# A change to a kernel

A Trainium2 kernel in Tile. Each change is traced through the code before it is run; then its result is given, and at the end why.

## The reference

~~~python
import math
import jax, jax.numpy as jnp
from jax import lax
import numpy as np
D_MODEL = 1024
BATCH = 1
SEQ = 1024
DEPTH = 1
CHUNK = 64
Q_BLOCK = 128
CONV_WIDTH = D_MODEL // 2
CONV_K = 3
DA_HEADS = 4
DA_HEAD_DIM = 64
DA_V_DIM = 2 * DA_HEAD_DIM
DA_QK_WIDTH = 2 * DA_HEADS * DA_HEAD_DIM
DA_V_WIDTH = DA_HEADS * DA_V_DIM
D_FF = 2816
ROPE_THETA = 10000.0
NORM_EPS = 1e-6
LAMBDA_STD = 0.1
IN_SPLITS = [CONV_WIDTH, CONV_WIDTH, CONV_WIDTH, DA_QK_WIDTH, DA_QK_WIDTH, DA_V_WIDTH, D_MODEL, D_MODEL]
IN_WIDTH = sum(IN_SPLITS)
kernel_name = "hybrid_conv_diffattn_macaron_block"
def rms_norm(x, g):
    xf = x.astype(jnp.float32)
    y = xf * lax.rsqrt(jnp.mean(xf * xf, axis=-1, keepdims=True) + NORM_EPS)
    return (y * g.astype(jnp.float32)).astype(x.dtype)
def swiglu(x, w_gate, w_up, w_down):
    return (jax.nn.silu(x @ w_gate) * (x @ w_up)) @ w_down
def rope_tables(seq, dim):
    inv_freq = 1.0 / (ROPE_THETA ** (jnp.arange(0, dim, 2, dtype=jnp.float32) / dim))
    ang = jnp.arange(seq, dtype=jnp.float32)[:, None] * inv_freq[None, :]
    return jnp.cos(ang)[:, None, :], jnp.sin(ang)[:, None, :]
def apply_rope(x, cos, sin):
    xf = x.astype(jnp.float32)
    x1, x2 = jnp.split(xf, 2, axis=-1)
    out = jnp.concatenate([x1 * cos - x2 * sin, x2 * cos + x1 * sin], axis=-1)
    return out.astype(x.dtype)
def short_gated_conv(xc, b_gate, c_gate, conv_w):
    z = c_gate * xc
    rhs = conv_w[:, None, :].astype(z.dtype)
    zc = lax.conv_general_dilated(z, rhs, window_strides=(1,), padding=[(CONV_K - 1, 0)],
                                  dimension_numbers=('NWC', 'WIO', 'NWC'),
                                  feature_group_count=z.shape[-1])
    return b_gate * zc
def diff_attention(q, k, v, lam):
    bsz, seq = q.shape[0], q.shape[1]
    nb = seq // Q_BLOCK
    scale = 1.0 / math.sqrt(DA_HEAD_DIM)
    k_chunk = jnp.arange(seq) // CHUNK
    qb = q.reshape(bsz, nb, Q_BLOCK, 2 * DA_HEADS, DA_HEAD_DIM).transpose(1, 0, 2, 3, 4)
    def block(args):
        q_blk, blk_idx = args
        s = jnp.einsum('bqhd,bkhd->bhqk', q_blk, k).astype(jnp.float32) * scale
        q_chunk = (blk_idx * Q_BLOCK + jnp.arange(Q_BLOCK)) // CHUNK
        mask = k_chunk[None, :] <= q_chunk[:, None]
        s = jnp.where(mask[None, None], s, -jnp.inf)
        p = jax.nn.softmax(s, axis=-1).reshape(bsz, DA_HEADS, 2, Q_BLOCK, seq)
        a = p[:, :, 0] - lam * p[:, :, 1]
        return jnp.einsum('bhqk,bkhe->bqhe', a.astype(v.dtype), v)
    o = lax.map(block, (qb, jnp.arange(nb)))
    return o.transpose(1, 0, 2, 3, 4).reshape(bsz, seq, DA_HEADS, DA_V_DIM)
def setup_inputs(seed: int = 0) -> dict:
    key = jax.random.key(seed)
    ks = jax.random.split(key, 24)
    f32 = jnp.float32
    def w(k, shape, fan_in):
        return jax.random.normal(k, shape, f32) * (fan_in ** -0.5)
    def gain(k, shape):
        return 1.0 + 0.02 * jax.random.normal(k, shape, f32)
    L = DEPTH
    return {
        "x": jax.random.normal(ks[0], (BATCH, SEQ, D_MODEL), f32),
        "norm_ffn1": gain(ks[1], (L, D_MODEL)),
        "ffn1_gate": w(ks[2], (L, D_MODEL, D_FF), D_MODEL),
        "ffn1_up": w(ks[3], (L, D_MODEL, D_FF), D_MODEL),
        "ffn1_down": w(ks[4], (L, D_FF, D_MODEL), D_FF),
        "norm_mix": gain(ks[5], (L, D_MODEL)),
        "w_in": w(ks[6], (L, D_MODEL, IN_WIDTH), D_MODEL),
        "b_gate": 0.01 * jax.random.normal(ks[7], (L, 2 * D_MODEL), f32),
        "conv_w": w(ks[8], (L, CONV_K, CONV_WIDTH), CONV_K),
        "w_conv_out": w(ks[9], (L, CONV_WIDTH, D_MODEL), CONV_WIDTH),
        "lambda_q1": LAMBDA_STD * jax.random.normal(ks[10], (L, DA_HEAD_DIM), f32),
        "lambda_k1": LAMBDA_STD * jax.random.normal(ks[11], (L, DA_HEAD_DIM), f32),
        "lambda_q2": LAMBDA_STD * jax.random.normal(ks[12], (L, DA_HEAD_DIM), f32),
        "lambda_k2": LAMBDA_STD * jax.random.normal(ks[13], (L, DA_HEAD_DIM), f32),
        "subln_g": gain(ks[14], (L, DA_V_DIM)),
        "w_attn_out": w(ks[15], (L, DA_V_WIDTH, D_MODEL), DA_V_WIDTH),
        "w_o": w(ks[16], (L, D_MODEL, D_MODEL), D_MODEL),
        "norm_ffn2": gain(ks[17], (L, D_MODEL)),
        "ffn2_gate": w(ks[18], (L, D_MODEL, D_FF), D_MODEL),
        "ffn2_up": w(ks[19], (L, D_MODEL, D_FF), D_MODEL),
        "ffn2_down": w(ks[20], (L, D_FF, D_MODEL), D_FF),
        "norm_final": gain(ks[21], (D_MODEL,)),
    }
def reference(x, norm_ffn1, ffn1_gate, ffn1_up, ffn1_down, norm_mix, w_in, b_gate, conv_w,
              w_conv_out, lambda_q1, lambda_k1, lambda_q2, lambda_k2, subln_g, w_attn_out, w_o,
              norm_ffn2, ffn2_gate, ffn2_up, ffn2_down, norm_final):
    bsz, seq, _ = x.shape
    cos, sin = rope_tables(seq, DA_HEAD_DIM)
    split_pts = list(np.cumsum(IN_SPLITS)[:-1])
    h = x
    for l in range(DEPTH):
        h = h + 0.5 * swiglu(rms_norm(h, norm_ffn1[l]), ffn1_gate[l], ffn1_up[l], ffn1_down[l])
        u = rms_norm(h, norm_mix[l])
        proj = u @ w_in[l]
        xc, bg, cg, q, k, v, g_conv, g_attn = jnp.split(proj, split_pts, axis=-1)
        y_conv = short_gated_conv(xc, bg, cg, conv_w[l]) @ w_conv_out[l]
        q = apply_rope(q.reshape(bsz, seq, 2 * DA_HEADS, DA_HEAD_DIM), cos, sin)
        k = apply_rope(k.reshape(bsz, seq, 2 * DA_HEADS, DA_HEAD_DIM), cos, sin)
        v = v.reshape(bsz, seq, DA_HEADS, DA_V_DIM)
        lambda_init = 0.8 - 0.6 * math.exp(-0.3 * l)
        lam = (jnp.exp(jnp.sum(lambda_q1[l].astype(jnp.float32) * lambda_k1[l].astype(jnp.float32)))
               - jnp.exp(jnp.sum(lambda_q2[l].astype(jnp.float32) * lambda_k2[l].astype(jnp.float32)))
               + lambda_init)
        o = diff_attention(q, k, v, lam)
        o = rms_norm(o, subln_g[l]) * (1.0 - lambda_init)
        y_attn = o.reshape(bsz, seq, DA_V_WIDTH) @ w_attn_out[l]
        g_conv = jax.nn.sigmoid(g_conv + b_gate[l, :D_MODEL])
        g_attn = jax.nn.sigmoid(g_attn + b_gate[l, D_MODEL:])
        h = h + (g_conv * y_conv + g_attn * y_attn) @ w_o[l]
        h = h + 0.5 * swiglu(rms_norm(h, norm_ffn2[l]), ffn2_gate[l], ffn2_up[l], ffn2_down[l])
    return rms_norm(h, norm_final)
_drawn_inputs = setup_inputs
def setup_inputs(seed=0):
    import zlib
    import numpy as np
    out = dict(_drawn_inputs(seed))
    spreads = {}
    factors = {'norm_ffn1': 4.77,
     'b_gate': 26.346,
     'lambda_q1': 200.0,
     'subln_g': 41.768,
     'norm_ffn2': 21.657,
     'norm_final': 20.915,
     'lambda_q2': 43.28,
     'lambda_k2': 8.0}
    for name, (base, spread) in spreads.items():
        noise = np.random.default_rng([zlib.crc32(name.encode()), seed]).standard_normal(out[name].shape)
        drawn = base * np.exp(spread * noise) if base else spread * noise
        out[name] = __import__('jax').numpy.asarray(drawn.astype(out[name].dtype))
    for name, factor in factors.items():
        out[name] = (out[name] * factor).astype(out[name].dtype)
    return out
~~~

## The kernel

This version passes the check below. Parts that the changes do not touch are left out, as marked.

~~~python
import math
from collections import deque
from contextlib import ExitStack
import numpy as np
import concourse.bass as bass
import concourse.tile as tile
from concourse import mybir
from concourse._compat import with_exitstack
from concourse.masks import make_identity
F32 = mybir.dt.float32
F32R = mybir.dt.float32r
AF = mybir.ActivationFunctionType
ALU = mybir.AluOpType
AX = mybir.AxisListType
P = 128
SEQ = 1024
TH = 512
D = 1024
DFF = 2816
NFP = DFF // 256
NWP = 20
EPS = 1e-6
HEADS = 4
LAM_INIT = 0.8 - 0.6 * math.exp(-0.3 * 0)
NEG_BIG = -1.5e38
C_G1, C_GM, C_G2, C_GF = 0, 8, 16, 24
C_BG = 32
C_CW = 48
C_SUB = 60
C_N = 61
SCHEME = {
# ... lines 32 to 39 left out
ORDER_PAIR = (2, 4, 5, 3, 1, 7, 6)
ORDER_RES = (5, 3, 1, 7, 4, 2, 6)
class Blocks:
    def __init__(self, k, nk):
        self.k, self.nk = k, nk
        self.q = [[None, None], [None, None]]
        self.made = {}
        self.left = {}
    def tiles(self, i):
        k = self.k
        if i not in self.made:
            self.made[i] = (k.t("Q", [P, self.nk, TH], F32R), k.t("Q", [P, self.nk, TH], F32R))
        hi, lo = self.made[i]
        def one(c):
            k.combo(SCHEME[i][1], lambda kk, t: self.q[kk][t][:, c, :], hi[:, c], lo[:, c], k.b_hi_act, k.b_lo_pool, "b")
        return [lambda c=c: one(c) for c in range(self.nk)]
    def plan(self, i):
        if i in self.left or i in self.made:
            return
        self.left[i] = deque()
        def first():
            self.left[i].extend(self.tiles(i))
        self.left[i].append(None)
        def step():
            l = self.left[i]
            if not l:
                return
            if l[0] is None:
                l.popleft()
                first()
            l.popleft()()
        for _ in range(self.nk):
            self.k.bg.append(step)
        self.step = step
    def get(self, i):
        if i not in self.left and i not in self.made:
            self.plan(i)
        l = self.left[i]
        if l and l[0] is None:
            l.popleft()
            l.extend(self.tiles(i))
        while l:
            l.popleft()()
        return self.made[i]
class K:
    BUFS = {"Q": 18, "A": 4, "F": 4, "C": 10, "Sa": 2, "Sb": 2}
    AHEAD = 4
    BG = 4
    HP = 400
# ... lines 89 to 92 left out
    def __init__(self, ctx, tc, io):
        self.tc = tc
        self.nc = tc.nc
        self.io = io
        self.n = 0
        ep = lambda **kw: ctx.enter_context(tc.tile_pool(**kw))
        self.sb = ep(name="sb", bufs=1)
        self.psum = ep(name="psum", bufs=1, space=bass.MemoryType.PSUM)
        self.dram = ep(name="dram", bufs=1, space=bass.MemoryType.DRAM)
        self.acc = {}
        self.queue = deque()
        self.bg = deque()
        self.rot = self.na = 0
        self.half = None
    def t(self, tag, shape, dtype=F32, bufs=None):
        self.n += 1
        return self.sb.tile(shape, dtype, tag=tag, name=f"{tag}_{self.n}", bufs=bufs or self.BUFS.get(tag, 1))
    def C(self, dtype=F32):
        return self.t("C", [P, TH], dtype)
    PS_BUFS = {"ps": 2, "sc": 2, "ot": 1, "at": 1}
    def ps(self, tag="ps"):
        self.n += 1
        w = SEQ if tag == "sc" else TH
        return self.psum.tile([P, w], F32, tag=tag, name=f"{tag}_{self.n}", bufs=self.PS_BUFS[tag])
    def psd(self):
        kind = ("ps", "sc", "half", "at", "ot", "sc", "half", "ps")[self.rot % 8]
        self.rot += 1
        if kind == "half":
            return self.half
        r = self.ps(kind)
        if kind == "sc":
            self.half = r[:, TH:]
            return r[:, :TH]
        return r
    def dt(self, name, shape):
        return self.dram.tile(shape, F32, tag=name, name=name)
    def submit(self, prep, run):
        self.queue.append((run, prep()))
        if len(self.queue) > self.AHEAD:
            self.step()
    def step(self):
        run, a = self.queue.popleft()
        run(a)
    def flush(self):
        while self.queue:
            self.step()
        self.rot, self.half = 0, None
    def background(self, n=None):
        for _ in range(min(len(self.bg), n or self.BG)):
            self.bg.popleft()()
    def share(self, key, frac):
        a = self.acc.get(key, 0.0) + frac
        hit = a >= 1.0 - 1e-9
        self.acc[key] = a - 1.0 if hit else a
        return hit
    def tt(self, out, a, b, op, pool=0.0, key="tt"):
        e = self.nc.gpsimd if self.share(key, pool) else self.nc.vector
        e.tensor_tensor(out, a, b, op)
    def split(self, src, hi, lo, hi_act=1.0, lo_pool=0.0, key="s"):
        if self.share(key + "h", hi_act):
            self.nc.scalar.copy(hi, src)
        else:
            self.nc.vector.tensor_copy(hi, src)
        self.tt(lo, src, hi.bitcast(F32), ALU.subtract, lo_pool, key + "l")
    def combo(self, terms, get, hi, lo, hi_act, lo_pool, key):
        a = get(terms[0][0], terms[0][1])
        if len(terms) == 2:
# ... lines 160 to 165 left out
            if len(a.shape) == 3:
                s = s.rearrange("p (a b) -> p a b", b=a.shape[2])
            self.tt(s, a, b, ALU.add if terms[1][2] > 0 else ALU.subtract, self.add_pool, "add")
            a = s
        self.split(a, hi, lo, hi_act, lo_pool, key)
    def make_a(self, i, get, nk):
        self.na += 1
        o = self.t("AF"[self.na % 2], [P, 2, nk, P], F32R)
        self.combo(SCHEME[i][0], get, o[:, 0], o[:, 1], 1.0, self.lo_pool, "a")
        return o
    def mm3(self, ps, a, b, nk):
        hi, lo = b
        mm = self.nc.tensor.matmul
        for k in range(nk):
            mm(ps, a[:, 0, k], hi[:, k], start=k == 0, stop=False)
            mm(ps, a[:, 0, k], lo[:, k], start=False, stop=False)
            mm(ps, a[:, 1, k], hi[:, k], start=False, stop=k == nk - 1)
    def load_raw(self, src):
        r = self.t("Q", [P, 2, 8, P])
        self.nc.sync.dma_start(r, src)
        return r
    def plain_jobs(self, raws, H, dones, evac):
        made, acc = {}, {}
        def job(x, o, t, kk, n):
            def prep():
                if t == 0:
                    self.na += 1
                    a = made[x, o, kk] = self.t("AF"[self.na % 2], [P, 2, 4, P], F32R)
                    self.split(raws[x][:, o, 4 * kk : 4 * kk + 4, :], a[:, 0], a[:, 1], 1.0, 0.5, "pa")
                return made[x, o, kk]
            def run(a):
                hi, lo = H(kk, t)
                if n == 0:
                    acc[x, o, t] = self.psd()
                ps = acc[x, o, t]
                mm = self.nc.tensor.matmul
                for q in range(4):
                    mm(ps, a[:, 0, q], hi[:, q], start=n == 0 and q == 0, stop=False)
                    mm(ps, a[:, 0, q], lo[:, q], start=False, stop=False)
                    mm(ps, a[:, 1, q], hi[:, q], start=False, stop=n == 1 and q == 3)
                self.background()
                if n == 1:
# ... lines 208 to 210 left out
            return prep, run
        return [job(x, o, t, kk, n) for t in range(2) for n, kk in enumerate((0, 1)) for x in range(len(raws)) for o in range(2)]
    def pair_jobs(self, raw, B, done, order=ORDER_PAIR):
        nc = self.nc
# ... lines 215 to 218 left out
        def job(n, i):
            def prep():
                return self.make_a(i, lambda o, k: raw[:, o, 4 * k : 4 * k + 4, :], 4)
            def run(a):
# ... lines 223 to 228 left out
                for (o, t, s) in SCHEME[i][2]:
                    if (o, t) not in C:
                        C[o, t] = self.C()
                        if s > 0:
                            nc.scalar.copy(C[o, t], ps)
                        else:
                            nc.scalar.mul(C[o, t], ps, -1.0)
                    else:
                        nc.vector.tensor_tensor(C[o, t], C[o, t], ps, ALU.add if s > 0 else ALU.subtract)
                    left[o, t] -= 1
                    if left[o, t] == 0:
                        done(o, t, C[o, t])
            return prep, run
        return [job(n, i) for n, i in enumerate(order)]
    def two(self, a, b, first):
        if first:
            return [a[0], b[0], a[1], b[1]] + a[2:] + b[2:]
        return [x for ab in zip(a, b) for x in ab]
    def res_chunk(self, B, Wq, h, nk, scale, done=None, pre=None):
        nc = self.nc
        last = {}
        for i in ORDER_RES:
            for (o, t, s) in SCHEME[i][2]:
                last[o, t] = i
        def job(n, i, j):
            def prep():
                if n == 0 and j == 0:
                    B.get(i)
                if j == 0 and n + 1 < 7:
                    B.plan(ORDER_RES[n + 1])
                return self.make_a(i, lambda o, k: Wq[o][k][:, :nk, j * P : (j + 1) * P], nk)
            def run(a):
                b = B.get(i)
                ps = self.psd()
                self.mm3(ps, a, b, nk)
                self.background(2 if done is None else None)
                for (o, t, s) in SCHEME[i][2]:
                    hs = h[o][t][:, j, :]
                    nc.vector.scalar_tensor_tensor(hs, ps, scale * s, hs, ALU.mult, ALU.add)
                    if done is not None and last[o, t] == i:
                        done(o, t, j)
            return prep, run
        for n, i in enumerate(ORDER_RES):
            if n == 4 and pre is not None:
                pre()
            for j in range(4):
                self.submit(*job(n, i, j))
    def rstd(self, ps, n, width, light=False):
        nc = self.nc
        y = self.C()[:, :width]
        v = self.C()[:, :width]
        nc.scalar.activation(y, ps, AF.Abs_reciprocal_sqrt, bias=self.eps, scale=1.0 / n)
        nc.vector.tensor_scalar(v, ps, 0.5 / n, 0.5 * EPS, ALU.mult, ALU.add)
        a = self.C()[:, :width]
        if light:
            nc.scalar.activation(a, y, AF.Square)
            nc.gpsimd.tensor_tensor(v, a, v, ALU.mult)
        else:
            nc.vector.tensor_tensor(a, y, y, ALU.mult)
            nc.vector.tensor_tensor(v, a, v, ALU.mult)
        nc.vector.scalar_tensor_tensor(a, v, -1.5, y, ALU.add, ALU.mult)
        return a
    def setup(self):
        nc = self.nc
        self.cst = self.t("cst", [P, C_N])
        nc.sync.dma_start(self.cst, self.io["consts"])
        self.ones = self.t("ones", [P, P])
        nc.vector.memset(self.ones, 1.0)
        self.eps = self.t("eps", [P, 1])
        nc.vector.memset(self.eps, EPS)
        self.ng = self.t("ng", [P, 32])
        nc.vector.tensor_scalar(self.ng, self.cst[:, 0:32], -1.0, None, ALU.mult)
    def ffn_loads(self, wg, wu):
        return [self.load_raw(wg[0]), self.load_raw(wu[0])]
    def ffn_in(self, raws, B, wg, wu, gd, plain=None):
        nc = self.nc
        for j in range(NFP):
            rg, ru = raws
            G = {}
            def gate_done(o, t, c, G=G):
                G[o, t] = c
                nc.scalar.activation(c, c, AF.Silu)
            def up_done(o, t, c, G=G, j=j):
                g = G[o, t]
                self.tt(g, g, c, ALU.mult, 0.75, "gu")
                nc.sync.dma_start(gd[o][t][:, j, :], g)
            if j == 0 and plain is not None:
                jobs = self.plain_jobs((rg, ru), plain[0], (gate_done, up_done), plain[1])
            else:
                jobs = self.two(self.pair_jobs(rg, B, gate_done), self.pair_jobs(ru, B, up_done), False)
            for n, (p, r) in enumerate(jobs):
                if n == 2 and j + 1 < NFP:
                    raws = [self.load_raw(wg[j + 1]), self.load_raw(wu[j + 1])]
                self.submit(p, r)
    CH = ((0, 4), (4, 8), (8, 11))
    def ffn_out(self, hsrc, gd, wd, done, pre=None):
        nc = self.nc
        h = [[None, None], [None, None]]
        for c, (j0, j1) in enumerate(self.CH):
            nk = j1 - j0
            B = Blocks(self, nk)
            Wq = [[None, None], [None, None]]
            for i in ORDER_RES:
                for (k, t, s) in SCHEME[i][1]:
                    if B.q[k][t] is None:
                        B.q[k][t] = self.t("Q", [P, nk, TH])
                        nc.sync.dma_start(B.q[k][t], gd[k][t][:, j0:j1, :])
                for (o, k, s) in SCHEME[i][0]:
                    if Wq[o][k] is None:
                        Wq[o][k] = self.t("Q", [P, nk, TH])
                        nc.sync.dma_start(Wq[o][k], wd[k, o, :, j0:j1, :])
                for (o, t, s) in SCHEME[i][2]:
                    if h[o][t] is None:
                        h[o][t] = self.t("Q", [P, 4, TH])
                        nc.sync.dma_start(h[o][t], hsrc[o][t])
            if c == len(self.CH) - 1:
                done.h = h
                self.res_chunk(B, Wq, h, nk, 0.5, done, pre)
            else:
                self.res_chunk(B, Wq, h, nk, 0.5)
    def load_h(self, src):
        h = [[None, None], [None, None]]
        for t in range(2):
            for o in range(2):
                h[o][t] = self.t("Q", [P, 4, TH])
                self.nc.sync.dma_start(h[o][t], src[o][t])
        return h
class Finish:
    def __init__(self, k, gcol, spill):
        self.k, self.gcol, self.spill = k, gcol, spill
        self.h = None
        self.st, self.cnt = {}, {0: 0, 1: 0}
        self.B = Blocks(k, 4)
    def __call__(self, o, t, j):
        k, nc = self.k, self.k.nc
        src = self.h[o][t][:, j, :]
        sq = k.C()
        nc.scalar.activation(sq, src, AF.Square)
        if t not in self.st:
            self.st[t] = sq
        else:
            k.tt(self.st[t], self.st[t], sq, ALU.add)
        if self.B.q[o][t] is None:
            self.B.q[o][t] = k.t("Q", [P, 4, TH])
        c = self.gcol + 4 * o + j
        nc.scalar.activation(self.B.q[o][t][:, j, :], src, AF.Copy, scale=k.ng[:, c : c + 1])
        if self.spill is not None and j == 3:
            nc.sync.dma_start(self.spill[o][t], self.h[o][t])
        self.cnt[t] += 1
        if self.cnt[t] == 8:
            k.bg.append(lambda: self.scale(t))
            for a in range(2):
                for b in range(4):
                    k.bg.append(lambda a=a, b=b: self.apply(t, a, b))
            self.after(t)
    def scale(self, t):
        k = self.k
        ps = k.psd()
        with k.tc.high_priority(offset=k.HP):
            k.nc.tensor.matmul(ps, k.ones, self.st[t], start=True, stop=True)
            self.r = k.rstd(ps, D, TH)
    def apply(self, t, a, b):
        u = self.B.q[a][t][:, b, :]
        with self.k.tc.high_priority(offset=self.k.HP):
            self.k.tt(u, u, self.r, ALU.mult, 0.35, "u")
    def after(self, t):
        for i in (2, 4) if t == 0 else (5,):
            self.B.plan(i)
class Start:
    def __init__(self, k, x, wg, wu):
        nc = k.nc
        self.k = k
        self.h = [[k.t("Q", [P, 4, TH]) for _ in range(2)] for _ in range(2)]
        self.raws = [k.t("Q", [P, 2, 8, P]) for _ in range(2)]
        self.r, self.s = {}, {}
        self.B = Blocks(k, 4)
        self.B.q = self.h
        for t in range(2):
            for o in range(2):
                for j in (0, 2):
                    nc.sync.dma_start(self.h[o][t][:, j : j + 2], x[o][t][:, j : j + 2])
                    if t == 0:
                        q = 4 * o + 0
                        if j == 0:
                            nc.sync.dma_start(self.raws[0][:, 0, q : q + 4], wg[:, 0, q : q + 4])
                if t == 0:
                    nc.sync.dma_start(self.raws[0][:, 1, q : q + 4], wg[:, 1, q : q + 4])
                    nc.sync.dma_start(self.raws[1][:, :, q : q + 4], wu[:, :, q : q + 4])
    def gain(self, o, j):
        return self.k.ng[:, C_G1 + 4 * o + j : C_G1 + 4 * o + j + 1]
    def operand(self, o, t):
        k, nc = self.k, self.k.nc
        if (o, t) not in self.s:
            hi, lo = self.s[o, t] = k.t("Q", [P, 4, TH], F32R), k.t("Q", [P, 4, TH], F32R)
            for j in range(4):
                src = self.h[o][t][:, j]
                nc.scalar.activation(hi[:, j], src, AF.Copy, scale=self.gain(o, j))
                nc.vector.scalar_tensor_tensor(lo[:, j], src, self.gain(o, j), hi[:, j].bitcast(F32), ALU.mult, ALU.subtract)
            if o == 1:
                self.norm(t)
        return self.s[o, t]
    def norm(self, t):
        k, nc = self.k, self.k.nc
        st = {}
        def square(o, j):
            sq = k.C()
            nc.scalar.activation(sq, self.h[o][t][:, j], AF.Square)
            if not st:
                st[0] = sq
            else:
                k.tt(st[0], st[0], sq, ALU.add, 1.0, "st")
        for o in range(2):
            for j in range(4):
                square(o, j)
        ps = k.psd()
        nc.tensor.matmul(ps, k.ones, st[0], start=True, stop=True)
        self.r[t] = k.rstd(ps, D, TH)
        def apply(o, j):
            u = self.h[o][t][:, j]
            nc.vector.scalar_tensor_tensor(u, u, self.gain(o, j), self.r[t], ALU.mult, ALU.mult)
        for o in range(2):
            for j in range(4):
                k.bg.append(lambda o=o, j=j: apply(o, j))
        for i in (2, 4) if t == 0 else (5,):
            self.B.plan(i)
    def evac(self, c, ps, t):
        self.k.nc.vector.tensor_tensor(c, ps, self.r[t], ALU.mult)
class FinishMix(Finish):
    def __init__(self, k, gcol, spill):
        super().__init__(k, gcol, spill)
        self.ud = {x: k.dt(f"ud{x[0]}{x[1]}", [P, 4, TH]) for x in ((0, 1), (1, 0))}
    def apply(self, t, a, b):
        super().apply(t, a, b)
        if a != t:
            self.k.nc.sync.dma_start(self.ud[a, t][:, b, :], self.B.q[a][t][:, b, :])
class FinishOut(Finish):
    def apply(self, t, a, b):
        super().apply(t, a, b)
        self.k.nc.sync.dma_start(self.k.io["out"][a, t, :, b, :], self.B.q[a][t][:, b, :])
    def after(self, t):
        pass
class Mixer:
    def __init__(self, k):
        self.k = k
        d = k.dt
        self.qk = {(w, p): d(f"qk{w}{p}", [4, 64, SEQ]) for w in "qk" for p in range(2)}
        self.vd = [d(f"vd{h}", [P, SEQ]) for h in range(HEADS)]
        self.yd = [[d(f"yd{a}{t}", [P, 2, TH]) for t in range(2)] for a in range(2)]
        self.od = [[d(f"od{a}{t}", [P, 2, TH]) for t in range(2)] for a in range(2)]
        self.gd = [[d(f"gd{w}{j}", [P, 4, TH]) for j in range(4)] for w in range(2)]
        self.zd = [d(f"zd{j}", [P, SEQ]) for j in range(4)]
    def constants(self):
        k, nc = self.k, self.k.nc
        self.ident = k.t("ident", [P, P])
        make_identity(nc, self.ident)
        mm = k.C()
        nc.gpsimd.memset(mm[:, 0:192], 0.0)
        nc.gpsimd.memset(mm[0:1, 0:64], 1.0)
        nc.gpsimd.memset(mm[0:1, 128:192], NEG_BIG)
        self.mask = k.t("msk", [P, 192], F32R)
        nc.vector.tensor_copy(self.mask, mm[:, 0:192])
        lam = k.C()
        lv = k.C()[:, 0:256]
        nc.sync.dma_start(lv, k.io["lambdas"])
        nc.vector.tensor_tensor(lam[:, 0:64], lv[:, 0:64], lv[:, 64:128], ALU.mult)
        nc.vector.tensor_tensor(lam[:, 64:128], lv[:, 128:192], lv[:, 192:256], ALU.mult)
        ls = k.t("lams", [P, 4])
        nc.vector.tensor_reduce(ls[:, 0:2], lam[:, 0:128].rearrange("p (a b) -> p a b", b=64), AX.X, ALU.add)
        nc.scalar.activation(ls[:, 2:4], ls[:, 0:2], AF.Exp)
        self.nlam = k.t("nlam", [P, 1])
        nc.vector.tensor_tensor(self.nlam, ls[:, 3:4], ls[:, 2:3], ALU.subtract)
        nc.vector.tensor_scalar(self.nlam, self.nlam, LAM_INIT, None, ALU.subtract)
        self.gsub = k.t("gsub", [P, 1])
        nc.vector.tensor_scalar(self.gsub, k.cst[:, C_SUB : C_SUB + 1], -(1.0 - LAM_INIT), None, ALU.mult)
    def rope_done(self, which, p):
        k, nc = self.k, self.k.nc
        X = {}
        def done(o, t, c):
            X[o, t] = c
            if (1 - o, t) not in X:
                return
            x1, x2 = X[0, t], X[1, t]
            cos, sin = self.cs[:, 0, t * TH : (t + 1) * TH], self.cs[:, 1, t * TH : (t + 1) * TH]
            b, d = k.C(), k.C()
            tt = lambda *a: k.tt(*a, 0.5, "rope")
            tt(b, x2, sin, ALU.mult)
            tt(d, x1, sin, ALU.mult)
            tt(x1, x1, cos, ALU.mult)
            tt(x2, x2, cos, ALU.mult)
            tt(x1, x1, b, ALU.subtract)
            tt(x2, x2, d, ALU.add)
            dst = self.qk[which, p]
            for hh, x in ((0, x1), (1, x2)):
                for c4 in range(4):
                    nc.sync.dma_start(dst[c4, 32 * hh : 32 * hh + 32, t * TH : (t + 1) * TH], x[32 * c4 : 32 * c4 + 32, :])
        return done
    def v_done(self, p):
        def done(o, t, c):
            self.k.nc.sync.dma_start(self.vd[2 * p + o][:, t * TH : (t + 1) * TH], c)
        return done
    def conv_done(self, j):
        k, nc = self.k, self.k.nc
        X, Z = {}, {}
        def done(o, t, c):
            X[o, t] = c
            if (1 - o, t) not in X:
                return
            z = Z[t] = k.t("C", [P, TH + 2])
            k.tt(z[:, 2:], X[1, t], X[0, t], ALU.mult, 1.0, "z")
            if len(Z) < 2:
                return
            nc.gpsimd.memset(Z[0][:, 0:2], 0.0)
            nc.vector.tensor_copy(Z[1][:, 0:2], Z[0][:, TH:])
            w = lambda a: k.cst[:, C_CW + 3 * j + a : C_CW + 3 * j + a + 1]
            for th in range(2):
                zc, z = X[0, th], Z[th]
                nc.scalar.mul(zc, z[:, 2:], w(2))
                nc.vector.scalar_tensor_tensor(zc, z[:, 1 : TH + 1], w(1), zc, ALU.mult, ALU.add)
                nc.vector.scalar_tensor_tensor(zc, z[:, 0:TH], w(0), zc, ALU.mult, ALU.add)
                nc.sync.dma_start(self.zd[j][:, th * TH : (th + 1) * TH], zc)
        return done
    def bg_done(self, jp):
        k, nc = self.k, self.k.nc
        def done(o, t, c):
            zc = k.C()
            nc.sync.dma_start(zc, self.zd[2 * jp + o][:, t * TH : (t + 1) * TH])
            k.tt(c, c, zc, ALU.mult, 1.0, "bg")
            nc.sync.dma_start(self.yd[jp][t][:, o, :], c)
        return done
    def gate_bias(self, w, j, o):
        c = C_BG + 8 * w + j + 4 * o
        return self.k.cst[:, c : c + 1]
    def gate_done(self, w, j):
        k, nc = self.k, self.k.nc
        def done(o, t, c):
            if w == 0:
                nc.scalar.activation(c, c, AF.Sigmoid, bias=self.gate_bias(w, j, o))
            nc.sync.dma_start(self.gd[w][j][:, 2 * o + t, :], c)
        return done
    PAIRS = ([("k", 0), ("q", 0), ("v", 0), ("k", 1), ("q", 1), ("v", 1)]
             + [("c", 0), ("c", 1), ("b", 0), ("c", 2), ("c", 3), ("b", 1)]
             + [("g", 0, j) for j in range(4)] + [("g", 1, j) for j in range(4)])
    def loads(self):
        k = self.k
        r = [k.load_raw(k.io["w_in"][0]), k.load_raw(k.io["w_in"][1])]
        self.cs = k.t("Q", [P, 2, SEQ])
        k.nc.sync.dma_start(self.cs, k.io["rope"])
        return r
    def jobs(self, idx, raw, B):
        pr = self.PAIRS[idx]
        done = {"k": lambda: self.rope_done("k", pr[1]), "q": lambda: self.rope_done("q", pr[1]),
                "v": lambda: self.v_done(pr[1]), "c": lambda: self.conv_done(pr[1]),
                "b": lambda: self.bg_done(pr[1]), "g": lambda: self.gate_done(pr[1], pr[2])}[pr[0]]()
        return self.k.pair_jobs(raw, B, done)
    def head(self, h):
        k, nc = self.k, self.k.nc
        p, c0 = h // 2, 2 * (h % 2)
        kst = k.t("Q", [P, 2, SEQ], F32R)
        v = k.t("Q", [P, 2, 8, P], F32R)
        self.kv[h] = (kst, v)
        for s in range(2):
            kds = []
            for a in range(2):
                kd = k.C()
                for r in range(2):
                    nc.sync.dma_start(kd[64 * r : 64 * r + 64, :], self.qk["k", p][c0 + s][:, a * TH : (a + 1) * TH])
                kds.append(kd)
            yield
            for a, kd in enumerate(kds):
                ks = kst[:, s, a * TH : (a + 1) * TH]
                nc.scalar.copy(ks, kd)
                nc.gpsimd.tensor_tensor(ks[64:128], kd[64:128], ks[64:128].bitcast(F32), ALU.subtract)
                yield
        vraws = []
        for a in range(2):
            vraws.append(k.C())
            nc.sync.dma_start(vraws[a], self.vd[h][:, a * TH : (a + 1) * TH])
        yield
        for a, vraw in enumerate(vraws):
            tp = k.ps("at")
            for b in range(4):
                nc.tensor.transpose(tp[:, b * P : (b + 1) * P], vraw[:, b * P : (b + 1) * P], self.ident)
            src = tp.rearrange("p (b n) -> p b n", n=P)
            k.split(src, v[:, 0, 4 * a : 4 * a + 4], v[:, 1, 4 * a : 4 * a + 4], 1.0, 0.0, "v")
            yield
    def load_q(self, h, qp):
        k, nc = self.k, self.k.nc
        p, c0 = h // 2, 2 * (h % 2)
        qraw = k.t("C", [P, 2, 256])
        for r in range(2):
            nc.sync.dma_start(qraw[64 * r : 64 * r + 64], self.qk["q", p][c0 : c0 + 2, :, qp * 256 : (qp + 1) * 256].rearrange("s f n -> f s n"))
        qs = self.qs[h, qp] = k.t("A", [P, 2, 2, 256], F32R)
        yield
        nc.scalar.copy(qs[:, 0], qraw)
        nc.gpsimd.tensor_tensor(qs[:, 1], qraw, qs[:, 0].bitcast(F32), ALU.subtract)
    def score(self, h, qp, qb, s):
        k, nc = self.k, self.k.nc
        qs, kst = self.qs[h, qp], self.kv[h][0]
        n = (2 * qp + qb + 1) * P
        sc = k.ps("sc")
        for a in range(0, n, TH):
            w = min(TH, n - a)
            for hl in range(2):
                nc.tensor.matmul(sc[:, a : a + w], qs[:, hl, s, qb * P : (qb + 1) * P], kst[:, s, a : a + w],
                                 start=hl == 0, stop=hl == 1 and a + w < n)
        nc.tensor.matmul(sc[:, n - 64 : n], self.mask[:, 0:128], self.mask[:, 128:192], start=False, stop=True)
        self.sc[h, qp, qb, s] = sc[:, :n]
    def peak(self, h, qp, qb, s):
        k, nc = self.k, self.k.nc
        sc = self.sc[h, qp, qb, s]
        if s == 0:
            self.e[h, qp, qb] = k.t("Q", [P, 2, SEQ]), k.t("sm", [P, 8], bufs=4)
        sm = self.e[h, qp, qb][1]
        nc.vector.tensor_reduce(sm[:, s : s + 1], sc, AX.X, ALU.max)
    def expo(self, h, qp, qb, s):
        k, nc = self.k, self.k.nc
        sc = self.sc.pop((h, qp, qb, s))
        e, sm = self.e[h, qp, qb]
        nc.scalar.mul(sm[:, 2 + s : 3 + s], sm[:, s : s + 1], -0.125)
        nc.scalar.activation(e[:, s, : sc.shape[1]], sc, AF.Exp, bias=sm[:, 2 + s : 3 + s], scale=0.125, accum_out=sm[:, 4 + s : 5 + s])
    def combine(self, h, qp, qb):
        k, nc = self.k, self.k.nc
        e, sm = self.e[h, qp, qb]
        n = (2 * qp + qb + 1) * P
        nc.vector.reciprocal(sm[:, 6:8], sm[:, 4:6])
        nc.vector.tensor_tensor(sm[:, 7:8], sm[:, 7:8], self.nlam, ALU.mult)
        nc.gpsimd.tensor_scalar(e[:, 0, :n], e[:, 0, :n], sm[:, 6:7], 1.0, ALU.mult, ALU.mult)
        nc.vector.scalar_tensor_tensor(e[:, 0, :n], e[:, 1, :n], sm[:, 7:8], e[:, 0, :n], ALU.mult, ALU.add)
    def turn(self, h, qp, i):
        k, nc = self.k, self.k.nc
        if i > qp:
            return
        tp = k.ps("at").rearrange("p (b q n) -> p b q n", b=2, q=2)
        for b in range(2):
            for qb in range(2):
                if not (i == qp and b == 1 and qb == 0):
                    e = self.e[h, qp, qb][0]
                    nc.tensor.transpose(tp[:, b, qb], e[:, 0, (2 * i + b) * P : (2 * i + b + 1) * P], self.ident)
        self.tp[h, qp, i] = tp
    def turned(self, h, qp, i):
# ... lines 669 to 672 left out
        at = self.at[h, qp, i] = k.t("A", [P, 2, 2, 2, P], F32R)
        if i == qp:
            for b in range(2):
                k.split(tp[:, b, b:], at[:, 0, b, b:], at[:, 1, b, b:], 1.0, 0.0, "at")
            for qb in range(2):
                self.e.pop((h, qp, qb))
        else:
            k.split(tp, at[:, 0], at[:, 1], 1.0, 0.0, "at")
    def av(self, h, qp, i):
# ... lines 682 to 684 left out
        at = self.at.pop((h, qp, i))
# ... lines 686 to 689 left out
        for b in range(2):
            f = 1 if i == qp and b == 1 else 0
            for m, (x, y) in enumerate(((0, 0), (0, 1), (1, 0))):
                nc.tensor.matmul(ot[:, f * P :], v[:, x, 2 * i + b], at[:, y, b, f:].rearrange("p q n -> p (q n)"),
                                 start=i == 0 and b == 0 and m == 0, stop=i == qp and b == 1 and m == 2)
    def result(self, h, qp):
        k, nc = self.k, self.k.nc
        osb = k.C()[:, :256]
        nc.scalar.activation(osb, self.ot.pop((h, qp)), AF.Copy)
        q0 = (qp % 2) * 256
        nc.sync.dma_start(self.od[h // 2][qp // 2][:, h % 2, q0 : q0 + 256], osb)
    def attend(self, fill, late):
        self.tp, self.at, self.ot = {}, {}, {}
        units = [(h, qp) for h in range(HEADS) for qp in (range(4) if h % 2 == 0 else range(3, -1, -1))]
        for _ in self.head(0):
            pass
        for _ in self.load_q(*units[0]):
# ... lines 707 to 710 left out
        for n in range(len(units) + 2):
            u = units[n] if n < len(units) else None
            p = units[n - 1] if 0 < n <= len(units) else None
            on = lambda f, x, *a: f(*x, *a) if x is not None else None
            ql = self.load_q(*units[n + 1]) if n + 1 < len(units) else empty
            if n % 4 == 1 and n // 4 + 1 < HEADS:
                nxt = self.head(n // 4 + 1)
            next(nxt, None)
# ... lines 719 to 741 left out
            on(self.expo, u, 1, 0)
            if p is not None and p[1] > 0:
                self.av(*p, 0)
            fill()
# ... lines 746 to 751 left out
            on(self.expo, u, 1, 1)
            if p is not None and p[1] > 1:
                self.av(*p, 1)
            fill()
            on(self.turn, p, 3)
            on(self.turned, p, 3)
            if p is not None and p[1] > 2:
                self.av(*p, 2)
            on(self.combine, u, 1)
# ... lines 761 to 764 left out
    def plain(self, idxs, f):
        k, nc = self.k, self.k.nc
        H = {(0, 0): f.B.get(2), (1, 1): f.B.get(5)}
# ... lines 768 to 776 left out
        def weights(i, o):
            if i not in raw:
                raw[i] = k.load_raw(k.io["w_in"][i])
            r = []
            for kk in range(2):
                a = k.t("F", [P, 2, 4, P], F32R)
                k.split(raw[i][:, o, 4 * kk : 4 * kk + 4, :], a[:, 0], a[:, 1], 1.0, 0.5, "pw")
                r.append(a)
            return r
# ... lines 786 to 788 left out
        for n, (i, o) in enumerate(todo):
            a = ws
            _, w, j = self.PAIRS[i]
            for t in range(2):
                ps = k.ps()
                c = 0
                for kk in range(2) if t == 0 else (1, 0):
                    hi, lo = H[kk, t]
                    for q in range(4):
                        for x, y in ((0, hi), (0, lo), (1, hi)):
                            nc.tensor.matmul(ps, a[kk][:, x, q], y[:, q], start=c == 0, stop=c == 23)
                            c += 1
                        if q == 1 and late is not None:
                            late()
                            late = None
                        if q % 2:
                            yield
                def late(ps=ps, o=o, t=t, w=w, j=j):
                    g = k.C()
                    nc.scalar.copy(g, ps)
                    nc.sync.dma_start(self.gd[w][j][:, 2 * o + t, :], g)
                if t == 0 and n + 1 < len(todo):
                    ws = weights(*todo[n + 1])
                if t == 1 and o == 0 and i + 1 in idxs:
                    raw[i + 1] = k.load_raw(k.io["w_in"][i + 1])
        late()
    def split_y(self, src):
        k = self.k
        r = k.t("Q", [P, 2, 2, TH], F32R)
        for j in range(2):
            k.split(src[:, j], r[:, 0, j], r[:, 1, j], 0.7, 0.4, "y")
        return r
    def merge(self, w, yq, wsrc, m):
        k, nc = self.k, self.k.nc
        def weights(j, o):
            raw = k.t("C", [P, 4, P])
            nc.sync.dma_start(raw, wsrc[j][:, o])
            a = k.t("F", [P, 2, 4, P], F32R)
            k.split(raw, a[:, 0], a[:, 1], 1.0, 0.5, "ma")
            return a
        def gates(j, o, t):
            g = k.C()
            nc.sync.dma_start(g, self.gd[w][j][:, 2 * o + t, :])
            if w == 1:
                nc.scalar.activation(g, g, AF.Sigmoid, bias=self.gate_bias(w, j, o))
            return g
        todo = [(j, o) for j in range(4) for o in range(2)]
        G = 2
        ws = {x: weights(*x) for x in todo[:G]}
        for n in range(0, len(todo), G):
            for t in range(2):
                for i, (j, o) in enumerate(todo[n : n + G]):
                    g = gates(j, o, t)
                    a = ws[j, o] if t == 0 else ws.pop((j, o))
                    ps = k.ps()
                    c = 0
                    for kk in range(4):
                        if c == 6:
                            yield
                        b = yq[kk // 2][t]
                        for x, y in ((0, 0), (0, 1), (1, 0)):
                            nc.tensor.matmul(ps, a[:, x, kk], b[:, y, kk % 2], start=c == 0, stop=c == 11)
                            c += 1
                    if t == 1 and n + G < len(todo):
                        ws[todo[n + G + i]] = weights(*todo[n + G + i])
                    ms = m[o][t][:, j]
                    if w == 0:
                        nc.scalar.copy(ms, ps)
                        nc.gpsimd.tensor_tensor(ms, ms, g, ALU.mult)
                    else:
                        nc.vector.tensor_tensor(g, ps, g, ALU.mult)
                        k.tt(ms, ms, g, ALU.add, 0.5, "ms")
                    yield
    NPLAIN = 4
    def run(self, raws, f, load_h, done, pre):
        k, nc, io = self.k, self.k.nc, self.k.io
        B = f.B
        self.constants()
        self.kv, self.qs, self.e, self.sc = {}, {}, {}, {}
        raws = list(raws)
        ns = NWP - self.NPLAIN
        def project(jobs):
            for n, (p, r) in enumerate(jobs):
                if n == 2 and len(raws) < ns:
                    raws.append(k.load_raw(io["w_in"][len(raws)]))
                k.submit(p, r)
        project(k.two(self.jobs(0, raws[0], B), self.jobs(1, raws[1], B), True))
        for idx in range(2, ns):
            project(self.jobs(idx, raws[idx], B))
        k.flush()
        ET = mybir.EngineType
        with k.tc.manual_schedule(engines={ET.PE, ET.DVE, ET.Activation, ET.Pool}):
            m = [[k.t("Q", [P, 4, TH]) for t in range(2)] for a_ in range(2)]
            yq = [[None, None], [None, None]]
            def values():
                for t in range(2):
                    for a in range(2):
                        yq[a][t] = k.t("Q", [P, 2, 2, TH], F32R)
                        y = [k.C(), k.C()]
                        for j in range(2):
                            nc.sync.dma_start(y[j], self.yd[a][t][:, j])
                        yield
                        for j in range(2):
                            k.split(y[j], yq[a][t][:, 0, j], yq[a][t][:, 1, j], 1.0, 1.0, "y")
            oq = [[None, None], [None, None]]
            def normed():
                for t in (1, 0):
# ... lines 896 to 902 left out
                    for x, y in ys.items():
                        sq = k.C()
                        nc.scalar.activation(sq, y, AF.Square)
                        pss[x] = k.psd()
                        nc.tensor.matmul(pss[x], k.ones, sq, start=True, stop=True)
                        yield
                    for (a, j), y in ys.items():
                        r = k.rstd(pss[a, j], P, TH, True)
                        nc.vector.scalar_tensor_tensor(y, y, self.gsub, r, ALU.mult, ALU.mult)
                        k.split(y, oq[a][t][:, 0, j], oq[a][t][:, 1, j], 1.0, 0.0, "oq")
                        yield
            def filling():
                yield from self.plain(range(ns, NWP), f)
                for _ in late:
                    pass
                yield from self.merge(0, yq, io["w_conv_out"], m)
# ... lines 919 to 923 left out
        for _ in normed():
            next(fill, None)
            next(fill, None)
        for _ in fill:
            pass
        for _ in self.merge(1, oq, io["w_attn_out"], m):
            pass
        W = [[None, None], [None, None]]
        for o in range(2):
            for kk in range(2):
                W[o][kk] = k.t("Q", [P, 4, TH])
                nc.sync.dma_start(W[o][kk], io["w_o"][kk, o])
        done.h = load_h()
        Bm = Blocks(k, 4)
# ... lines 938 to 940 left out
def block_kernel(ctx, tc, io):
# ... lines 942 to 946 left out
    xq = [[io["x"][o, t] for t in range(2)] for o in range(2)]
    raws = {}
    k.setup()
    f = Start(k, xq, io["ffn1_gate"][0], io["ffn1_up"][0])
    k.ffn_in(f.raws, f.B, io["ffn1_gate"], io["ffn1_up"], g1d, (f.operand, f.evac))
    f = FinishMix(k, C_GM, h1d)
    mix = Mixer(k)
    k.ffn_out(xq, g1d, io["ffn1_down"], f, lambda: raws.update(m=mix.loads()))
    f2 = Finish(k, C_G2, h2d)
    mix.run(raws["m"], f, lambda: k.load_h(h1d), f2,
            lambda: raws.update(f2=k.ffn_loads(io["ffn2_gate"], io["ffn2_up"])))
    k.ffn_in(raws["f2"], f2.B, io["ffn2_gate"], io["ffn2_up"], g2d)
    f = FinishOut(k, C_GF, None)
    k.ffn_out(h2d, g2d, io["ffn2_down"], f)
    k.flush()
    k.background(100)
def _pairs(w, cols):
    kt = w.shape[0] // P
    a = w.reshape(kt, P, -1, P)[:, :, cols]
    a = a.reshape(kt, P, len(cols) // 2, 2, P)
    return np.ascontiguousarray(a.transpose(2, 1, 3, 0, 4))
def _quads(w):
    kt = w.shape[0] // P
    a = w.reshape(2, kt // 2, P, 2, TH)
    return np.ascontiguousarray(a.transpose(0, 3, 2, 1, 4))
def _cols(v):
    return v.reshape(-1, P).T
def _rope():
    p = (10000.0 ** (np.arange(0, 64, 2) / 64.0)).astype(np.float32)
    inv = np.float32(1.0) / p
    ang = (np.arange(SEQ, dtype=np.float32)[:, None] * inv[None, :]).astype(np.float64)
    cos, sin = np.cos(ang).astype(np.float32), np.sin(ang).astype(np.float32)
    return np.stack([np.tile(cos.T, (4, 1)), np.tile(sin.T, (4, 1))], axis=1)
def _w_in(w):
    c = {"xc": 0, "bg": 512, "cg": 1024, "q": 1536, "k": 2048, "v": 2560, "gc": 3072, "ga": 4096}
    tiles = []
    for kind, *r in Mixer.PAIRS:
# ... lines 984 to 990 left out
        elif kind == "b":
            tiles += [c["bg"] + (2 * r[0] + o) * P + np.arange(P) for o in range(2)]
        else:
            tiles += [c["gc" if r[0] == 0 else "ga"] + (r[1] + 4 * o) * P + np.arange(P) for o in range(2)]
    return _pairs(w[:, np.concatenate(tiles)], list(range(2 * NWP)))
def kernel(**inputs):
# ... lines 997 to 1001 left out
    def down(w):
        return _quads(w.reshape(NFP, 2, P, D).transpose(1, 0, 2, 3).reshape(DFF, D))
# ... lines 1004 to 1024 left out
    arrays = {n: np.ascontiguousarray(a, dtype=np.float32) for n, a in arrays.items()}
    nc = bacc.Bacc("TRN2", target_bir_lowering=False, num_devices=1)
    io = {n: nc.dram_tensor(f"in_{n}", a.shape, F32, kind="ExternalInput").ap() for n, a in arrays.items()}
    io["out"] = nc.dram_tensor("out_0", (2, 2, P, 4, TH), F32, kind="ExternalOutput").ap()
    with tile.TileContext(nc, schedule_with_timeline_sim=True) as tc:
        block_kernel(tc, io)
    r = run_bass_kernel_spmd(nc, [{f"in_{n}": a for n, a in arrays.items()}], core_ids=[0])
# ... lines 1032 to 1035 left out
~~~

## The check

Each version is built for the chip and then run in the instruction-level simulator with its race detector on. The run must end, and the outputs must be finite and agree with the reference within bounds. A version can fail by a data race, a semaphore race, a deadlock, NaN or inf, wrong values, a read of memory that it has not written, or a refusal by the build. The simulator fills memory that was never written with NaN and refuses most reads of bytes that still belong to an earlier tile. Tile gives a tile its slot at its first write; tiles of one tag take their slots in the order in which the code first writes them, while other ready work may be reordered; a deadlock over slots is found when the kernel is built.

## Change 1, to the kernel above

~~~diff
--- before.py
+++ after.py
@@ -398,24 +398,30 @@
     def __init__(self, k, x, wg, wu):
         nc = k.nc
         self.k = k
-        self.h = [[k.t("Q", [P, 4, TH]) for _ in range(2)] for _ in range(2)]
+        self.h = [[None, None], [None, None]]
         self.raws = [k.t("Q", [P, 2, 8, P]) for _ in range(2)]
         self.r, self.s = {}, {}
         self.B = Blocks(k, 4)
         self.B.q = self.h
-        for t in range(2):
+        self.x = x
+        dma = nc.sync.dma_start
+        for kk in range(2):
+            q = slice(4 * kk, 4 * kk + 4)
+            h = self.h[kk][0] = k.t("Q", [P, 4, TH])
+            dma(h[:, 0:2], x[kk][0][:, 0:2])
+            dma(self.raws[0][:, 0, q], wg[:, 0, q])
+            dma(h[:, 2:4], x[kk][0][:, 2:4])
+            dma(self.raws[0][:, 1, q], wg[:, 1, q])
             for o in range(2):
-                for j in (0, 2):
-                    nc.sync.dma_start(self.h[o][t][:, j : j + 2], x[o][t][:, j : j + 2])
-                    if t == 0:
-                        q = 4 * o + 0
-                        if j == 0:
-                            nc.sync.dma_start(self.raws[0][:, 0, q : q + 4], wg[:, 0, q : q + 4])
-                if t == 0:
-                    nc.sync.dma_start(self.raws[0][:, 1, q : q + 4], wg[:, 1, q : q + 4])
-                    nc.sync.dma_start(self.raws[1][:, :, q : q + 4], wu[:, :, q : q + 4])
-    def gain(self, o, j):
-        return self.k.ng[:, C_G1 + 4 * o + j : C_G1 + 4 * o + j + 1]
+                dma(self.raws[1][:, o, q], wu[:, o, q])
+            self.operand(kk, 0)
+        self.norm(0)
+        for kk in range(2):
+            h = self.h[kk][1] = k.t("Q", [P, 4, TH])
+            dma(h, x[kk][1])
+    def gain(self, o, j, neg=False):
+        c = C_G1 + 4 * o + j
+        return (self.k.ng if neg else self.k.cst)[:, c : c + 1]
     def operand(self, o, t):
         k, nc = self.k, self.k.nc
         if (o, t) not in self.s:
@@ -424,8 +430,9 @@
                 src = self.h[o][t][:, j]
                 nc.scalar.activation(hi[:, j], src, AF.Copy, scale=self.gain(o, j))
                 nc.vector.scalar_tensor_tensor(lo[:, j], src, self.gain(o, j), hi[:, j].bitcast(F32), ALU.mult, ALU.subtract)
-            if o == 1:
-                self.norm(t)
+            if (o, t) == (0, 1):
+                self.operand(1, 1)
+                self.norm(1)
         return self.s[o, t]
     def norm(self, t):
         k, nc = self.k, self.k.nc
@@ -445,14 +452,14 @@
         self.r[t] = k.rstd(ps, D, TH)
         def apply(o, j):
             u = self.h[o][t][:, j]
-            nc.vector.scalar_tensor_tensor(u, u, self.gain(o, j), self.r[t], ALU.mult, ALU.mult)
+            nc.vector.scalar_tensor_tensor(u, u, self.gain(o, j, True), self.r[t], ALU.mult, ALU.mult)
         for o in range(2):
             for j in range(4):
                 k.bg.append(lambda o=o, j=j: apply(o, j))
         for i in (2, 4) if t == 0 else (5,):
             self.B.plan(i)
     def evac(self, c, ps, t):
-        self.k.nc.vector.tensor_tensor(c, ps, self.r[t], ALU.mult)
+        self.k.nc.vector.scalar_tensor_tensor(c, ps, -1.0, self.r[t], ALU.mult, ALU.mult)
 class FinishMix(Finish):
     def __init__(self, k, gcol, spill):
         super().__init__(k, gcol, spill)
~~~

### Trace

1. The diff, in order.
   - Hunk 1 (`Start.__init__`): `self.h` starts as four `None`, and the `Q` tiles are made in the loops. The DMAs of `x`, `wg`, `wu` are regrouped by `kk`. `operand(kk, 0)` and `norm(0)` now run in the constructor, taking tags `Q`, `C` and one `psd()` region. The t=1 loads become whole-tile DMAs.
   - Also in hunk 1: `gain` reads `cst` by default and `ng` when `neg` is set.
   - Hunk 2 (`operand`): at (0,1) it also calls `operand(1, 1)` and `norm(1)`.
   - Hunk 3: `apply` uses `gain(o, j, True)`, and `evac` becomes a `scalar_tensor_tensor` with -1.0.

2. Names and initialisation. `k.setup()` comes before `Start(...)` in `block_kernel`. It writes `cst`, `ones`, `eps` and `ng`, the four constants that the constructor's calls now read. `self.r`, `self.s` and `self.B` are set above the loops, and `k.bg` is made in `K.__init__`. `self.B.q = self.h` aliases the outer list. `self.h[kk][0] = ...` and `self.h[kk][1] = ...` mutate its inner lists, so the lazy lambda `self.q[kk][t][:, c, :]` sees the real tiles. `self.x` is stored and unused.

3. Are all bytes loaded?
   - For kk=0, q is 0:4: `h00[:,0:2]`, `raws[0][:,0,0:4]`, `h00[:,2:4]`, `raws[0][:,1,0:4]`, then `raws[1][:,0,0:4]` and `raws[1][:,1,0:4]`.
   - For kk=1, q is 4:8, with h10.
   - Both raws of shape [P,2,8,P] are therefore full, and h00 and h10 are full over 4 blocks. h01 and h11 come in one DMA each from `x[0][1]` and `x[1][1]`, with index order [o][t] as `xq` builds it.
   - `operand(kk, 0)` reads `self.h[kk][0]`, just loaded. `norm(0)` reads h00 and h10, both loaded. Nothing unwritten is read.

4. Signs. In `rstd`, y is about 1/sqrt(m) and v is 0.5·m, so y²v is 0.5 and (0.5−1.5)·y = −y; `r` is the negative of the norm factor.
   - Before: operand x·(−g), product with the weights, times r, which is positive.
   - After: operand x·(+g), product, times −1.0, times r, which is also positive.
   - `apply`: u·(−g)·r is positive with `ng`, as later pairs need, because `pair_jobs` has no evac sign printed and got positive u before as well.
   - `Finish.__call__` uses `k.ng` directly and is untouched. All callers of `gain` are covered: two in `operand`, one in `apply`. The signs balance.

5. Does an in-place `apply` overtake a reader of raw h?
   - `norm(0)` appends 8 applies, then 4 steps of plan(2) and 4 of plan(4). `background()` pops 4 per run: runs 1 and 2 do the applies, run 3 plan 2, run 4 plan 4. `operand(0,0)`, `operand(1,0)` and the squares all precede the first apply in program order.
   - For t=1, the job order is `t`, then `kk`, so run 9 first calls `H(0, 1)`. Within it (0,1) is split, then (1,1), then `norm(1)` queues the applies, which run in runs 9 and 10. Without the nested call, applies would precede the raw read of h11; with it they follow.
   - `operand(1,1)` does not meet `(o, t) == (0, 1)`, so `norm(1)` runs once. The later `H(1, 1)` returns the cached pair. Tile orders the write after the reads.

6. Is `self.r[t]` set before `evac`? Lines 208 to 210 are left out, but `if n == 1:` guards them, so evac for t=0 comes in runs 5 to 8 and for t=1 in runs 13 to 16. r[0] is set in the constructor and r[1] in run 9. Closed.

7. PSUM rotation.
   - `psd` number 0 is `ps` #1 for norm(0). Then `acc` for t=0 takes number 1 `sc` #1 low, 2 its high half, 3 `at`, 4 `ot`.
   - In run 9 norm(1) takes number 5, `sc` #2 low. `acc` for t=1 takes 6, the high half of `sc` #2, then 7 `ps` #2, 8 `ps` #3, 9 `sc` #3 low.
   - Could the norm's `start=True` clear an open group? `sc` is [P,1024] fp32, two 2 KiB banks, and the Trainium skill's PSUM page states that a first matmul clears bits only in its own bank. Low and high are different banks, so no.
   - `ps` #3 takes the slot of `ps` #1, whose readers in `rstd` do not depend on run 11. `sc` #3 waits for the evacuation of accs (0,0,0) and (0,1,0) in runs 5 and 6.
   - Ten regions are consumed, as before (8 accumulators plus 2 norms), so the phase at j=1 is the same: number 10 is `half`, the high part of `sc` #3. No cycle.

8. `Q`, 18 slots, in first-write order: h00, raws0, raws1, s00 (2), h10, s10 (2), h01, h11 make 10. The j=1 raws, loaded at n==2, make 12. Plan 2 and plan 4 in runs 3 and 4 make 16. s01 makes 18 in run 9, and s11 then needs two releases. s00 was last read in runs 1 to 4, s10 in runs 5 to 8, and raws0/raws1 by the t=0 preps, none of which waits for s11. Live after that: h 4, raws 2, plans 4, s01 and s11 4, which is 14; plan 5 makes 16. The j=2 raws make 18, with s01 dying after run 12. No release waits on a later tile.

9. `C`, 10 slots. norm(0) takes 8 squares and y, v, a: tile 11 waits for one of squares 2 to 8, each released by its add. Does r[0] (tile 11) block? t=0 evacuation takes about one tile per accumulator, say 12 to 15, and norm(1) takes 16 to 26. Tile 21 may need the slot of r[0], whose last readers are the applies of runs 1 and 2 and the evacs of runs 5 to 8, all earlier. Tile 26 (r[1]) may reuse the slot of st (16), read last by the norm matmul, which y and v already follow. r[1] is last read by runs 13 to 16, before the C tiles of j=1 pile up. The omitted lines could shift the count by a few but give no dependence backwards.

10. `AF` tiles: eight `made` weights fill A 4 and F 4 and stay until t=1. Run 9's new work needs none, and runs 9 to 16 release them. The tag traffic is unaltered.

11. Operand legality. `evac`: in0 is PSUM, the scalar an immediate, in1 and out SBUF; that is one PSUM tensor input, within the skill's PSUM limit of one for VectorE. `activation(..., AF.Copy, scale=...)` takes a [P,1] slice of `cst`, which is SBUF fp32 and full height. Columns are C_G1+4·o+j = 0 to 7, inside 61 and inside the 32 of `ng`. The `st` adds go to GpSimd on SBUF tiles only. `hi` and `lo` remain F32R written by the same instructions.

12. DRAM: the new DMAs only read inputs, so nothing in DRAM can race. Semaphores come from Tile; the diff writes none.

13. Weighing. No fault was met. The riskiest new access is the early in-place apply on h11, queued during `H(0, 1)`; it is closed by `self.operand(1, 1)` standing ahead of `self.norm(1)`. Second is the sign flip, closed by `scalar_tensor_tensor(c, ps, -1.0, self.r[t], ...)` with `gain(o, j, True)`. What remains uncertain is the omitted `plain_jobs` tail and slot timing. The forecast is a pass.

Verdict before the run: it passes the check (chance of passing: 90 in 100).

### Result

The version passed the check.

## Why change 1 passed

A near version gave wrong values:

~~~text
output 0 (1, 1024, 1024): relative error 9.988e-01 (under 2e-2 is asked for); farthest at (0, 554, 831): -47.315242767333984 for 70.71957397460938
~~~

From that version to this one:

~~~diff
--- before.py
+++ after.py
@@ -399,21 +399,25 @@
         nc = k.nc
         self.k = k
-        self.h = [[k.t("Q", [P, 4, TH]) for _ in range(2)] for _ in range(2)]
+        self.h = [[None, None], [None, None]]
         self.raws = [k.t("Q", [P, 2, 8, P]) for _ in range(2)]
         self.r, self.s = {}, {}
         self.B = Blocks(k, 4)
         self.B.q = self.h
-        for t in range(2):
+        self.x = x
+        dma = nc.sync.dma_start
+        for kk in range(2):
+            q = slice(4 * kk, 4 * kk + 4)
+            h = self.h[kk][0] = k.t("Q", [P, 4, TH])
+            dma(h[:, 0:2], x[kk][0][:, 0:2])
+            dma(self.raws[0][:, 0, q], wg[:, 0, q])
+            dma(h[:, 2:4], x[kk][0][:, 2:4])
+            dma(self.raws[0][:, 1, q], wg[:, 1, q])
             for o in range(2):
-                for j in (0, 2):
-                    nc.sync.dma_start(self.h[o][t][:, j : j + 2], x[o][t][:, j : j + 2])
-                    if t == 0:
-                        q = 4 * o + 0
-                        if j == 0:
-                            nc.sync.dma_start(self.raws[0][:, 0, q : q + 4], wg[:, 0, q : q + 4])
-                if t == 0:
-                    nc.sync.dma_start(self.raws[0][:, 1, q : q + 4], wg[:, 1, q : q + 4])
-                    nc.sync.dma_start(self.raws[1][:, :, q : q + 4], wu[:, :, q : q + 4])
-        self.operand(0, 0)
+                dma(self.raws[1][:, o, q], wu[:, o, q])
+            self.operand(kk, 0)
+        self.norm(0)
+        for kk in range(2):
+            h = self.h[kk][1] = k.t("Q", [P, 4, TH])
+            dma(h, x[kk][1])
     def gain(self, o, j, neg=False):
         c = C_G1 + 4 * o + j
@@ -421,6 +425,4 @@
     def operand(self, o, t):
         k, nc = self.k, self.k.nc
-        if o == 0 and t == 1:
-            self.norm(1)
         if (o, t) not in self.s:
             hi, lo = self.s[o, t] = k.t("Q", [P, 4, TH], F32R), k.t("Q", [P, 4, TH], F32R)
@@ -429,6 +431,7 @@
                 nc.scalar.activation(hi[:, j], src, AF.Copy, scale=self.gain(o, j))
                 nc.vector.scalar_tensor_tensor(lo[:, j], src, self.gain(o, j), hi[:, j].bitcast(F32), ALU.mult, ALU.subtract)
-            if (o, t) == (1, 0):
-                self.norm(0)
+            if (o, t) == (0, 1):
+                self.operand(1, 1)
+                self.norm(1)
         return self.s[o, t]
     def norm(self, t):
~~~

The near version broke in the second token half. `norm(1)` queues in-place applies on `self.h[o][1]`, while the operand split must read the raw tile. In `plain_jobs` the jobs run t=1, kk=0 as runs 9 to 12 and kk=1 as runs 13 to 16, each calling `H(kk, t)`. The passing code puts the call inside `if (o, t) not in self.s:`, and `self.operand(1, 1)` stands ahead of `self.norm(1)`. So both halves are split from raw data and the norm is taken once.

The near version tested `if o == 0 and t == 1:` outside that guard. `norm(1)` therefore ran four times, in runs 9 to 12, each time queuing eight more applies. The first four scaled h01 in run 9, so run 10 squared an already scaled tile and replaced `self.r[1]`. The next four scaled h11 in run 10, before run 13 split it, and `evac` used the last `r[1]`.

The message reports relative error 9.988e-01, farthest at token 554, which lies in the t=1 half (512 to 1023). That matches. The applies that the repeats queued scaled both tiles again in later runs, and `self.B.q = self.h` hands those tiles to the pairs after j=0. The share of each effect is not run. The rule comes from the code: Tile orders conflicting accesses as the code writes them, so the code order must itself be right.

On a chip. No chip run of this version is shown, and a pass in the simulator leaves that open.

The trace in hindsight. Step 5 decided it: it closed the early overwrite of h11 with the nested `operand(1, 1)` and noted that the norm runs once. Its remark that otherwise "applies would precede the raw read of h11" is part of what the near version did. It did not name repeated calls through `H`.

Step 2 is false in "the four constants that the constructor's calls now read": they read three, `cst`, `ones` and `eps`; in `Start`, `ng` is read only by the deferred `apply`.

Steps 6 and 9 leaned on the left-out evacuation lines. The pass settles the slot doubts of steps 9 and 13 for this build.

To carry over. When a change moves a call with side effects within a cached getter, check that it sits inside the cache test and that every raw read of a tile precedes the in-place updates it queues.
